# A change to a kernel

A Trainium2 kernel in raw Bass. Each change is traced through the code before it is run; then its result is given, and at the end why.

## The inputs

From the reference program:

~~~python
D_MODEL = 1024
BATCH = 1
SEQ = 512
DEPTH = 1
NORM_EPS = 1e-6
N_MOD = 6
RW_HEADS = 8
RW_HEAD_DIM = 64
RW_WIDTH = RW_HEADS * RW_HEAD_DIM
RW_DECAY_LORA = 64
RW_AAA_LORA = 64
RW_GATE_LORA = 128
RW_GN_EPS = 64e-5
RW_COLS = 3 * RW_WIDTH + RW_DECAY_LORA + RW_AAA_LORA + RW_GATE_LORA
NSA_HEADS = 8
NSA_KV_GROUPS = 2
NSA_HPG = NSA_HEADS // NSA_KV_GROUPS
NSA_HEAD_DIM = 64
NSA_WIDTH = NSA_HEADS * NSA_HEAD_DIM
NSA_KV_WIDTH = NSA_KV_GROUPS * NSA_HEAD_DIM
NSA_N_BRANCH = 3
NSA_COLS = NSA_WIDTH + 6 * NSA_KV_WIDTH + NSA_N_BRANCH * NSA_HEADS
CMP_LEN = 32
CMP_STRIDE = 16
CMP_RATIO = CMP_LEN // CMP_STRIDE
CMP_HIDDEN = 256
SEL_BLK = 64
SEL_RATIO = SEL_BLK // CMP_STRIDE
SEL_TOPN = 16
WINDOW = 512
Q_BLK = 128
ROPE_THETA = 10000.0
MASK_NEG = -1e30
SEL_FORCE = 1e9
N_BRANCHES = 2
MERGE_COLS = N_BRANCHES * D_MODEL
IN_COLS = RW_COLS + NSA_COLS + MERGE_COLS
N_EXPERT_GROUPS = 4
EXPERTS_PER_GROUP = 8
N_EXPERTS = N_EXPERT_GROUPS * EXPERTS_PER_GROUP
~~~

The reference program's inputs, by name, type and shape:

~~~text
x: float32 [1, 512, 1024]
c: float32 [1, 1024]
w_ada: float32 [1, 1024, 6144]
b_ada: float32 [1, 6144]
norm_mix_g: float32 [1, 1024]
w_in: float32 [1, 1024, 5144]
rwkv_mu: float32 [1, 1792]
rwkv_w0: float32 [1, 512]
rwkv_w2: float32 [1, 64, 512]
rwkv_a0: float32 [1, 512]
rwkv_a2: float32 [1, 64, 512]
rwkv_g2: float32 [1, 128, 512]
rwkv_kk: float32 [1, 512]
rwkv_ka: float32 [1, 512]
rwkv_rk: float32 [1, 8, 64]
rwkv_ln_w: float32 [1, 512]
rwkv_ln_b: float32 [1, 512]
cmp_pe_k: float32 [1, 32, 64]
cmp_w1_k: float32 [1, 2048, 256]
cmp_w2_k: float32 [1, 256, 64]
cmp_pe_v: float32 [1, 32, 64]
cmp_w1_v: float32 [1, 2048, 256]
cmp_w2_v: float32 [1, 256, 64]
p_rwkv: float32 [1, 512, 1024]
p_nsa: float32 [1, 512, 1024]
w_out: float32 [1, 1024, 1024]
norm_ffn_g: float32 [1, 1024]
w_router_grp: float32 [1, 1024, 4]
b_router_grp: float32 [1, 4]
w_router_exp: float32 [1, 1024, 32]
b_router_exp: float32 [1, 32]
moe_w_gate: float32 [1, 32, 1024, 512]
moe_w_up: float32 [1, 32, 1024, 512]
moe_w_down: float32 [1, 32, 512, 1024]
norm_final_g: float32 [1024]
~~~

## The kernel

This version passes the check below. Parts that the changes do not touch are left out, as marked.

~~~python
from contextlib import ExitStack
import numpy as np
import concourse.bass as bass
from concourse import mybir
P = 128
D = 1024
T = 512
NT = T // P
KD = D // P
RW = 512
HEADS = 8
HD = 64
# ... lines 13 to 17 left out
IN_COLS = GATE0 + 2 * D
# ... lines 19 to 22 left out
EH = 512
HALF = P // 2
NPAIR = E // 2
OVER = 2 * T // HALF - 1
NBLK = NPAIR + OVER
# ... lines 28 to 35 stand in the diff
I32 = mybir.dt.int32
U32 = mybir.dt.uint32
ALU = mybir.AluOpType
ACT = mybir.ActivationFunctionType
AX = mybir.AxisListType.X
def constants():
    f = np.float32
    i = np.arange(P)
    parts = {}
    parts["ident"] = np.eye(P)
    parts["incl"] = (i[:, None] <= i[None, :])
    parts["strict"] = (i[:, None] < i[None, :])
    half_of = np.arange(HD)
    for n in range(6):
        m = 1 << n
        same = (i[:, None] % HD // (2 * m)) == (half_of[None, :] // (2 * m))
        parts[f"lvl{n}"] = same & (i[:, None] % (2 * m) < m) & (half_of[None, :] % (2 * m) >= m)
    parts["lvlid"] = i[:, None] % HD == half_of[None, :]
    head_of = np.arange(RW) // HD
    parts["headsums"] = (head_of.reshape(CT, P).T[:, :, None] == np.arange(HEADS)).reshape(P, CT * HEADS)
    parts["headspread"] = (i[:, None] == head_of[None, :])
    parts["headsel"] = (i[:, None] // HD == np.arange(2)[None, :])
    parts["causal"] = np.where(i[None, :] <= i[:, None], 0.0, NEG)
    parts["ones"] = np.ones((P, P))
# ... lines 60 to 66 left out
    parts["ccos"] = np.tile(cos[end].T, (4, 1)) * f(0.5)
    parts["csin"] = np.concatenate([-sin[end].T, sin[end].T] * 2) * f(0.5)
    seen = np.concatenate([end, [T]])[None, :] <= np.arange(T)[:, None]
    parts["cmask"] = tile(np.where(seen, 0.0, NEG))
    parts["cseen"] = tile(seen.any(1, keepdims=True).astype(f))
    parts["expert"] = np.broadcast_to(np.arange(E), (P, E))
    parts["expert_down"] = np.broadcast_to(E - np.arange(E), (P, E))
    parts["group_down"] = np.broadcast_to(NG - np.arange(NG), (P, NG))
    parts["group_down_of"] = np.broadcast_to(NG - np.arange(E) // EG, (P, E))
    parts["iota"] = np.broadcast_to(i, (P, P))
    parts["place"] = i[:, None]
    parts["tile_of"] = np.broadcast_to(np.tile(np.arange(NT), 2), (P, 2 * NT))
    late = lambda k: 2 if k == "headspread" else 1 if k.startswith("lvl") else 0
    at, cols, n, common = {}, [], 0, 0
    for k in sorted(parts, key=late):
        at[k] = (n, n + parts[k].shape[1])
        n += parts[k].shape[1]
        common = common if late(k) else n
        cols.append(parts[k].astype(f))
    return np.concatenate(cols, 1), at, common
def stream_units(A):
    ada = A["w_ada"][0].rearrange("(p k) n -> p k n", k=KD)
    win = A["w_in"][0].rearrange("(p k) n -> p k n", k=KD)
    units = []
    def ada_unit(u):
        units.append((f"ada{u}", [(0, P, (KD, 512), ada[:, :, 512 * u:512 * u + 512])]))
# ... lines 93 to 100 stand in the diff
    ada_unit(5)
    win_unit("zr3", 1536, 256)
    ada_unit(6)
    win_unit("q", NSA0, 512)
    ada_unit(7)
    win_unit("kcvc", NSA0 + 512, 256)
    ada_unit(8)
    win_unit("kv", NSA0 + 768, 512)
    for u in (9, 10, 11):
        ada_unit(u)
    for j in range(2):
        for b in range(2):
            win_unit(f"zg{b}{j}", GATE0 + D * b + 512 * j, 512)
    for name in ("k", "v"):
        units.append((f"w1{name}", [(0, P, (16, 256), A[f"cmp_w1_{name}"][0].rearrange("(l q) f -> q l f", q=P))]))
    units.append(("p_rwkv", [(0, P, (4, D), A["p_rwkv"][0].rearrange("(j p) n -> p j n", j=4))]))
    p_nsa = A["p_nsa"][0].rearrange("(g j d) n -> g d j n", g=2, j=4)
    units.append(("p_nsa", [(HD * g, HD, (4, D), p_nsa[g]) for g in range(2)]))
    wo = A["w_out"][0].rearrange("(p k) n -> p k n", k=KD)
    for h in range(2):
        units.append((f"wo{h}", [(0, P, (4, D), wo[:, 4 * h:4 * h + 4, :])]))
    return units
def build(nc, A, out):
    consts_np, at, NC = constants()
    units = stream_units(A)
    index = {name: n for n, (name, _) in enumerate(units)}
    NU = len(units)
# ... lines 128 to 134 stand in the diff
    fills[R2 - 1] += 1
    fills[0] += 1
    with ExitStack() as top:
        stage_sems = []
        def sem(name):
            stage_sems.append(nc.alloc_semaphore(name))
            return stage_sems[-1]
# ... lines 142 to 151 left out
        cst = sb("cst", [P, NC])
        ones_bf = sb("ones_bf", [P, P], BF16)
        strict_bf = sb("strict_bf", [P, P], BF16)
        mod = sb("mod", [P, 6, D])
        ps = top.enter_context(nc.psum_tensor("ps", [P, 8, 512], F32))
        gates_dram = nc.dram_tensor("gates_dram", [2, T, D], F32).ap()
        u2_dram = nc.dram_tensor("u2_dram", [T, D], F32).ap()
        y_dram = nc.dram_tensor("y_dram", [NBLK * P, D], F32).ap()
        def C(name):
            a, b = at[name]
            return cst[:, a:b]
# ... lines 163 to 168 stand in the diff
            return ring_slot(where[index[name]])[:, 0:k * n].rearrange("p (k n) -> p k n", k=k)
        def need(eng, name):
            n = index[name]
            eng.wait_ge(unit_in[where[n]], arrived[n])
        def give_back(eng, name):
            eng.sem_inc(unit_free[where[index[name]]], 1)
        def load_units(eng, first, last):
# ... lines 176 to 184 stand in the diff
        class Chain:
            def __init__(self, eng, s):
                self.eng, self.s, self.n = eng, s, 0
            def __call__(self, ins):
# ... lines 189 to 191 left out
        def norm_mod(ctx, tag, src, u, uT, g_row, junk, shift, scale, keep_rows):
            s_sq, s_sc, s_rt, s_u, s_uT, s_ev, s_row = (sem(f"{tag}_{x}") for x in
# ... lines 194 to 199 left out
            def square(eng, i):
                if i:
                    eng.wait_ge(s_sq, i)
                eng.activation(junk, src[:, i, :], ACT.Square, accum_out=ss[:, i:i + 1]).then_inc(s_sq, 1)
            def mean(eng, a, b):
                eng.wait_ge(s_sq, b)
                eng.tensor_scalar(ms[:, a:b], ss[:, a:b], 1.0 / D, 1e-6, ALU.mult, ALU.add).then_inc(s_sc, b - a)
# ... lines 207 to 231 left out
            def evacuate(eng, i):
                for b in range(2):
                    eng.wait_ge(s_uT, 2 * i + b + 1)
                    eng.activation(uT[:, 4 * b:4 * b + 4, P * i:P * i + P],
                                   ps[:, (2 * i + b) % 4, :].rearrange("p (k t) -> p k t", k=4),
                                   ACT.Copy).then_inc(s_ev, 1)
# ... lines 238 to 263 left out
        early = alloc(attn, "early", [P, 2 * NT * (P + 1) + 2 * T])
# ... lines 265 to 268 left out
        csil = alloc(stage1, "csil", [P, KD])
# ... lines 270 to 276 left out
        acc = alloc(stage1, "acc", [P, 2, 512])
# ... lines 278 to 291 left out
        hx, h1, h2, h3 = (acc[:, 0, P * n:P * n + 4 * NCMP] for n in range(4))
        hidk = acc[:, 1, 0:4 * NCMP].rearrange("p (t g n) -> p t g n", t=2, g=2)
        hidv = vrep[:, :].rearrange("p (t g j n) -> p t g j n", t=2, g=2, j=4)
        kr = [acc[:, 1, P + 32 * n:P + 32 * n + NCMP] for n in range(2)]
# ... lines 296 to 307 left out
        s_c, s_h, s_small = sem("s_c"), sem("s_h"), sem("s_small")
        s_csig, s_dve, s_bf, s_par, s_parT = sem("s_csig"), sem("s_dve"), sem("s_bf"), sem("s_par"), sem("s_parT")
        s_acc, s_modp, s_mod, s_zp, s_ze, s_zbz, s_shift = (sem(f"s_{x}") for x in
            "acc modp mod zp ze zbz shift".split())
        c_ld, c_pe, c_kc, c_blk, c_g1, c_th, c_h, c_kT, c_dve, c_v0 = (
            sem(f"c_{n}") for n in "ld pe kc blk g1 th h kT dve v0".split())
        s_gd = [sem(f"s_gd{n}") for n in range(2)]
        (w_ld, w_th, w_kk, w_sq, w_ss, w_lp, w_e, w_rk, w_use, w_b, w_A, w_rn, w_pool, w_job,
# ... lines 316 to 321 stand in the diff
        ztiles += [("q", "q", i, 0) for i in range(NT)]
        ztiles += [("T", "kcvc", ZT_TILES + t, P * t) for t in range(2)]
        ztiles += [("kv", "kv", i, 0) for i in range(NT)]
        ztiles += [("gl", None, i, 0) for i in range(NT)]
        zg0 = len(ztiles)
        ztiles += [("zg", f"zg{b}{j}", i, 0) for j in range(2) for b in range(2) for i in range(NT)]
        last_of = {u: n for n, (_, u, _, _) in enumerate(ztiles) if u}
        ada_at, u = [], 4
        for _, name, _, _ in ztiles:
            ada_at.append([])
            while u < 12 and index[f"ada{u}"] < (index[name] if name else NU) + RP - 1:
                ada_at[-1].append(u)
# ... lines 334 to 339 left out
        job_at = {(kind, c): k for k, (_, kind, c) in enumerate(jobs)}
        by_act = [sum(kind in "HVWAU" for _, kind, _ in jobs[:k + 1]) for k in range(len(jobs))]
        by_dve = [sum(kind in "SBPKC" for _, kind, _ in jobs[:k + 1]) for k in range(len(jobs))]
        def jobs_after(n, kinds):
            return [(k, kind, c) for k, (at_, kind, c) in enumerate(jobs) if at_ == n and kind in kinds]
        def side(k):
            return ps[:, 6 + k % 2, :]
        scan_at, outs_at, exp_at = ({a: c for c, a in enumerate(t)} for t in
                                    ((18, 20, 22, 28), (19, 21, 23, 29), (18, 20, 22, 28)))
        with nc.Block() as block:
            @block.sync
# ... lines 351 to 360 stand in the diff
                for parity in range(2):
                    for g in range(2):
                        sp.dma_start(kc2[HD * parity:HD * parity + HD, :, g, 0:T - parity],
                                     kcvc[HD * g:HD * g + HD, :, parity:T]).then_inc(c_kc, 16)
                load_units(sp, index["w1k"], index["w1v"] + 1)
# ... lines 366 to 368 left out
            def _(pool):
                link = Chain(pool, w_pool)
                pool.dma_start(gcol[:, :], A["norm_mix_g"][0].rearrange("(p k) -> p k", k=KD)).then_inc(s_small, 16)
                pool.dma_start(bcol[:, :, :], A["b_ada"][0, 0:2 * D].rearrange("(s p k) -> p s k", s=2, k=KD))\
# ... lines 373 to 375 left out
                row = 0
                for name in ("rwkv_mu", "rwkv_w0", "rwkv_a0", "rwkv_kk", "rwkv_ka"):
                    v = A[name].rearrange("a (t p) -> (a t) p", p=P)
                    pool.dma_start(parr[row:row + v.shape[0], :], v).then_inc(s_par, 16)
# ... lines 380 to 388 stand in the diff
                pool.dma_start(lora[0:HD, :], A["rwkv_w2"][0]).then_inc(w_ld, 16)
                pool.dma_start(lora[HD:P, :], A["rwkv_a2"][0]).then_inc(w_ld, 16)
                for n, name in enumerate(("k", "v")):
                    pool.dma_start(pe_rows[:, n, :], A[f"cmp_pe_{name}"][0].rearrange("(l q) d -> l (q d)", q=2))\
# ... lines 393 to 413 left out
                for i in range(NT):
                    pool.wait_ge(s_ze, 21 + i)
                    for b in range(2):
                        k = kv[:, i, 256 * b:256 * b + 128].rearrange("p (h d) -> p h d", d=32)
                        kh = kv[:, i, 256 * b:256 * b + 128].rearrange("p (g c d) -> p g c d", c=2, d=32)
                        t, s_ = (rope_k[:, x_, :].rearrange("p (h d) -> p h d", d=32) for x_ in range(2))
# ... lines 420 to 423 left out
                        link(pool.tensor_tensor(s_, k, sin, ALU.mult))
# ... lines 425 to 429 left out
                for n in range(2):
                    for half in range(2):
                        for g in range(2):
                            src = kc2[:, n, g, :].rearrange("p (m r x) -> p r m x", r=8, x=2)
                            link(pool.tensor_tensor(blk[n][:, 8 * half:8 * half + 8, g, :],
                                                    src[:, :, half:half + NCMP, 0],
                                                    peT[:, n, 8 * half:8 * half + 8].unsqueeze(2)
                                                    .to_broadcast([P, 8, NCMP]), ALU.add))
                    pool.sem_inc(c_blk, 1)
                pool.wait_ge(c_ld, 96)
            @block.scalar
            def _(act):
                act.wait_ge(s_c, 32)
                act.activation(csig[:, :], crow[:, :], ACT.Sigmoid).then_inc(s_csig, 1)
                act.wait_ge(s_h, 16)
                for i in range(NT):
                    if i:
                        act.wait_ge(x_sq, i)
# ... lines 448 to 453 stand in the diff
                    act.wait_ge(x_T, n + 1)
                    act.activation(uT[:, 4 * b:4 * b + 4, P * i:P * i + P],
                                   ps[:, n % 4, :].rearrange("p (k t) -> p k t", k=4), ACT.Copy).then_inc(x_ev, 1)
                act.wait_ge(s_parT, 1)
                act.activation(par[:, :], ps[:, 6, 0:34], ACT.Copy).then_inc(s_mod, 1)
                nshift = 0
                for n, (kind, _, i, _) in enumerate(ztiles):
                    act.wait_ge(s_zp, n + 1)
                    src = ps[:, n % 4, :]
# ... lines 463 to 471 left out
                    elif kind == "gl":
                        dst, src = glog[:, i, :], ps[:, n % 4, 0:24]
# ... lines 474 to 482 left out
                    act.activation(dst, src, ACT.Sigmoid if kind == "zg" else ACT.Copy).then_inc(s_ze, 1)
# ... lines 484 to 503 left out
                    for k, kind, c in jobs_after(n, "HVWA"):
# ... lines 505 to 507 left out
                        elif kind == "V":
                            act.activation(vt[:, :, P * c:P * c + P], side(k).rearrange("p (i d) -> p i d", i=NT),
                                           ACT.Copy).then_inc(w_jobA, 1)
# ... lines 511 to 519 left out
                    if n in exp_at:
# ... lines 521 to 526 left out
                        act.activation(ee[:, :], logp[:, :], ACT.Exp, scale=DK).then_inc(w_e, 1)
                        lp = chunks(logp[:, :])
                        act.activation(chunks(ei[:, :]), lp[:, :, 1:], ACT.Exp, scale=-DK).then_inc(w_e, 1)
                        act.activation(e0s[:, c % 2, :], lp[:, :, 0], ACT.Exp, scale=-DK).then_inc(w_e, 1)
                    for u in ada_later[n]:
                        act.wait_ge(s_modp, u + 1)
                        act.activation(mod[:, u // 2, 512 * (u % 2):512 * (u % 2) + 512], ps[:, 4 + u % 2, :],
                                       ACT.Copy).then_inc(s_mod, 1)
                for n in range(2):
                    act.wait_ge(c_g1, n + 1)
                    act.activation(h2, h1, ACT.Tanh, scale=float(np.sqrt(2 / np.pi))).then_inc(c_th, 1)
            @block.vector
            def _(dve):
# ... lines 540 to 545 stand in the diff
                    a = acc[:, u % 2, :]
# ... lines 547 to 565 stand in the diff
                dve.wait_ge(s_small, 48)
                dve.wait_ge(s_modp, 4)
                link(dve.tensor_tensor(scol[:, :, :], ps[:, 4, 0:2 * KD].rearrange("p (s k) -> p s k", s=2), bcol[:, :, :],
                                       ALU.add))
                link(dve.scalar_tensor_tensor(scol[:, 1, :], scol[:, 1, :], 1.0, gcol[:, :], ALU.add, ALU.mult))
                dve.sem_inc(s_mod, 4)
                dve.wait_ge(x_ev, 2 * NT)
# ... lines 573 to 577 left out
                def scan_and_key(c):
                    dve.wait_ge(w_jobA, by_act[job_at["W", c]])
                    for i in range(NT):
                        link(dve.tensor_tensor_scan(wtab[:, P * i:P * i + P], C("ones"),
# ... lines 582 to 588 left out
                    dve.sem_inc(w_lp, 1)
# ... lines 590 to 608 left out
                def compressed_hidden(k, c):
                    pp = side(k)[:, 0:4 * NCMP]
                    if c == 0:
                        dve.wait_ge(s_modp, 12)
# ... lines 613 to 616 left out
                    dve.sem_inc(w_jobD, 1)
# ... lines 618 to 638 left out
                for n in range(len(ztiles) + 1):
                    kind, name, i, _ = ztiles[n] if n < len(ztiles) else ("end", None, 0, 0)
# ... lines 641 to 651 left out
                    if n == 10:
                        dve.wait_ge(w_jobA, by_act[job_at["H", 0]])
                        link(dve.tensor_scalar(norms[:, :], norms[:, :], 1e-12, None, ALU.max))
                        dve.reciprocal(norms[:, :], norms[:, :]).then_inc(w_rn, 1)
                    for k, what, c in jobs_after(n - 1, "SBPKC"):
                        dve.wait_ge(w_job, k + 1)
                        if what == "P":
# ... lines 659 to 661 left out
                            dve.sem_inc(c_pe, 1)
# ... lines 663 to 675 left out
                    for u in ada_at[n] if n < len(ztiles) else ():
                        ada(u)
                    if zg0 + 4 <= n < zg0 + 4 + NT:
# ... lines 679 to 682 left out
                        t, s_ = (v.rearrange("p (h d) -> p h d", d=32) for v in (zd[:, 0:512], wtab[:, :]))
# ... lines 684 to 687 left out
                        link(dve.tensor_tensor(s_, x_, sin, ALU.mult))
# ... lines 689 to 691 left out
            def _(pe):
                pe.wait_ge(s_const, 16)
                pe.wait_ge(s_c, 32)
                def spread_mod(u):
                    pe.wait_ge(s_acc, u + 1)
                    pe.wait_ge(s_mod, max(u, 5))
# ... lines 698 to 721 stand in the diff
                            pe.wait_ge(w_jobD, by_dve[k - 2])
                        else:
                            pe.wait_ge(w_jobA, by_act[k - 2])
                    if kind == "S":
                        pe.wait_ge(w_rn, 1)
                        ins = pe.matmul(side(k), spread[:, P * c:P * c + P], norms[:, :], start=True, stop=True)
                    elif kind == "V":
                        pe.wait_ge(s_shift, 9 + c)
                        for i in range(NT):
                            ins = pe.transpose(side(k)[:, P * i:P * i + P], vT[:, c, P * i:P * i + P], C("ident"))
# ... lines 732 to 735 left out
                    elif kind == "P":
                        pe.wait_ge(c_ld, 96)
                        for n_ in range(2):
                            ins = pe.transpose(side(k)[:, 16 * n_:16 * n_ + 16], pe_rows[:, n_, :], C("ident")[0:16, 0:16])
                    elif kind == "K":
                        w1 = "w1" + "kv"[c]
                        need(pe, w1)
                        pe.wait_ge(c_blk, c + 1)
                        for t in range(2):
                            for l in range(16):
                                ins = pe.matmul(side(k)[:, 2 * NCMP * t:2 * NCMP * (t + 1)],
                                                slot(w1, 16, 256)[:, l, P * t:P * t + P],
# ... lines 748 to 762 left out
                                                start=(t == 0), stop=(t == 1))
                    else:
                        pe.wait_ge(w_rk, c + 1)
                        for i in range(NT):
# ... lines 767 to 798 stand in the diff
                                            start=(k == 0), stop=(k == KD - 1))
                        elif kind == "gl":
                            ins = pe.matmul(ps[:, n % 4, 0:24], uT[:, k, P * i:P * i + P], wgl[:, k, :],
                                            start=(k == 0), stop=(k == KD - 1))
                        else:
                            w = slot(name, KD, 512)[:, k, :]
# ... lines 805 to 808 left out
                    if name and last_of[name] == n:
                        pe.wait_ge(s_zp, n + 1)
                        give_back(pe, name)
                    for u in ada_later[n]:
                        spread_mod(u)
                    if 6 <= n < 6 + CT:
# ... lines 815 to 821 left out
                        if c == CT - 1:
                            pe.wait_ge(w_ss, CT)
                            pe.sem_inc(w_job, 1)
# ... lines 825 to 844 left out
        (a_bf, a_qT, a_q, a_kT, a_k, a_sc, a_dve, a_cad, a_csub, a_cex, a_cp, a_cT, a_cTe, a_S, a_mx, a_ex, a_rc, a_scl, a_TR,
         a_evD, a_evA, a_PV, a_o, a_oe) = (
            sem(f"a_{n}") for n in ("bf qT q kT k sc dve cad csub cex cp cT cTe S mx ex rc scl TR "
# ... lines 848 to 850 left out
        GI = NI // CT
# ... lines 852 to 854 left out
        with nc.Block() as block:
            @block.sync
            def _(sp):
                load_units(sp, index["w1v"] + 1, index["wo0"])
            @block.gpsimd
            def _(pool):
                for t in range(NI):
                    j, i, _ = items[t]
# ... lines 863 to 870 left out
            def _(dve):
                link = Chain(dve, a_dve)
                dve.tensor_copy(causal_bf[:, :], C("causal")).then_inc(a_bf, 1)
                dve.tensor_copy(ident_bf[:, :], C("ident")).then_inc(a_bf, 1)
# ... lines 875 to 884 left out
                def compressed(step):
                    for g in range(2):
                        if step == 0:
# ... lines 888 to 891 left out
                            dve.sem_inc(a_cad, 1)
# ... lines 893 to 906 left out
                for t in range(NI + LAG):
# ... lines 908 to 913 left out
                    if 1 <= t <= NI:
                        dve.wait_ge(a_ex, t)
                        dve.reciprocal(rsum[:, (t - 1) % 4, :], rsum[:, (t - 1) % 4, :]).then_inc(a_rc, 1)
# ... lines 917 to 925 left out
            def _(act):
                for i in range(NT):
                    act.wait_ge(a_qT, i + 1)
                    act.activation(qT[:, :, P * i:P * i + P], ps[:, i, :].rearrange("p (j t) -> p j t", j=CT),
                                   ACT.Copy, scale=HD ** -0.5).then_inc(a_q, 1)
                for t in range(NI + LAG + 2):
# ... lines 932 to 945 left out
                    if 0 <= e < NI and e % 2 == 1:
# ... lines 947 to 949 left out
                        act.activation(probT[e % 2][:, :, 0:rows_of(e)], ps[:, 4:6, 0:rows_of(e)], ACT.Copy).then_inc(a_evA, 1)
                    if t == 7:
                        act.wait_ge(a_cT, 1)
                        act.activation(pcT[:, :, :], ps[:, 4:6, :], ACT.Copy).then_inc(a_cTe, 1)
                    o = (t - LAG - 1) // GI - 1
                    if o >= 0 and (t - LAG - 1) % GI == 0:
                        act.wait_ge(a_o, o + 1)
                        act.activation(ynT[:, o, :], ps[:, 6 + o % 2, :], ACT.Copy).then_inc(a_oe, 1)
            @block.tensor
            def _(pe):
                ident = C("ident")
# ... lines 961 to 1001 left out
                def weighted(t):
                    j, i, b = items[t]
                    evicted(t)
                    first, last = t % GI == 0, t % GI == GI - 1
# ... lines 1006 to 1053 left out
        q_ld, q_z, q_yc, q_sq, q_v, q_s, q_yb, q_done = (sem(f"q_{n}") for n in "ld z yc sq v s yb done".split())
# ... lines 1055 to 1110 left out
        g_gr, g_ge, g_ldA, g_ldP, g_xf0, g_xt0, g_x0, g_x0e, g_lm, g_t1, g_t1e, g_x, g_xe, g_xt, g_xte = (
            sem(f"g_{n}") for n in "gr ge ldA ldP xf0 xt0 x0 x0e lm t1 t1e x xe xt xte".split())
        g_t2, g_t2e, g_x2, g_x2e = (sem(f"g_{n}") for n in "t2 t2e x2 x2e".split())
        g_kb, g_kbe, g_w, g_we, g_u, g_ue, g_y, g_ye, g_s, g_se, g_dve, g_pool = (
            sem(f"g_{n}") for n in "kb kbe w we u ue y ye s se dve pool".split())
# ... lines 1116 to 1131 left out
        with nc.Block() as block:
            @block.sync
            def _(sp):
# ... lines 1135 to 1139 left out
            def _(pool):
                link = Chain(pool, g_pool)
                link(pool.memset(zeros[:, :], 0.0))
                pool.dma_start(y_dram[NPAIR * P:, :].rearrange("(b p) d -> p b d", p=P),
                               zeros[:, :].unsqueeze(1).to_broadcast([P, OVER, D])).then_inc(q_z, 16)
# ... lines 1145 to 1173 left out
            def _(dve):
# ... lines 1175 to 1200 left out
                def w_out(c):
# ... lines 1202 to 1205 left out
                    dve.sem_inc(g_we, 1)
                def state_out(c):
# ... lines 1208 to 1217 left out
                    dve.sem_inc(g_se, 1)
# ... lines 1219 to 1258 left out
            def _(act):
                def lower(c):
# ... lines 1261 to 1264 left out
                    act.activation(ld[c % 2][r, :, :, :], gb[c % 2][r, :, :, 1, 0:HD], ACT.Copy).then_inc(g_ldA, 1)
                lower(0)
                lower(1)
                for k in range(2):
                    for q_ in range(2):
                        act.wait_ge(g_x0, 2 * k + q_ + 1)
                        act.activation(xm[q_][:, :, :, :], wide8(2 + q_), ACT.Copy).then_inc(g_x0e, 1)
                    for n in range(1, NLV + 1):
                        for q_ in range(2):
                            act.wait_ge(g_x, nth(k, q_, n))
                            act.activation(xm[q_][:, :, :, :], wide8(2 + q_), ACT.Copy).then_inc(g_xe, 1)
                            act.wait_ge(g_xt, nth(k, q_, n))
                            if n < NLV:
                                act.activation(xt[q_][:, :, :, :], wide8(4 + q_), ACT.Copy).then_inc(g_xte, 1)
# ... lines 1279 to 1291 left out
                    for c in (2 * k, 2 * k + 1):
                        for m in range(2):
                            act.wait_ge(g_kb, 2 * c + m + 1)
                            act.activation(kb[:, m, :], ps[:, 6 + m, :], ACT.Copy).then_inc(g_kbe, 1)
                        act.wait_ge(g_u, c + 1)
                        act.activation(usb, ps[:, 2, :].rearrange("p (h d) -> p h d", h=HEADS), ACT.Copy).then_inc(g_ue, 1)
# ... lines 1298 to 1310 left out
            def _(pe):
                ident = C("ident")
                ar = zrT[:, :, :].rearrange("p t (c n) -> p t c n", c=NT)
                def gram(c, of, m, banks):
                    for j in range(2):
                        ct = 2 * m + j
                        for p_ in range(2):
                            r = halves[p_]
                            src = bt[r, ct, P * c:P * c + P] if of == "b" else zrT[r, 4 + ct, P * c:P * c + P]
# ... lines 1320 to 1391 left out
                def recur(c):
# ... lines 1393 to 1400 left out
                    for m in range(2):
                        for ct in range(CT):
                            src = (zrT[:, 4 + ct, P * c:P * c + P], bt[:, ct, P * c:P * c + P])[m]
# ... lines 1404 to 1449 left out
        q_g, q_fin, q_dve, q_pool = (sem(f"q_{n}") for n in "g fin dve pool".split())
        with nc.Block() as block:
            @block.gpsimd
            def _(pool):
                norm_bonus(pool, Chain(pool, q_pool), NT - 1)
            @block.scalar
            def _(act):
# ... lines 1457 to 1459 left out
            def _(dve):
# ... lines 1461 to 1475 left out
            def _(pe):
# ... lines 1477 to 1505 left out
        (m_yT, m_yTe, m_p, m_mg, m_mT, m_mTe, m_o, m_h, m_dve, m_h0, m_g, m_wr, m_lg) = (
            sem(f"m_{n}") for n in "yT yTe p mg mT mTe o h dve h0 g wr lg".split())
        m_gt = [sem(f"m_gt{n}") for n in range(2)]
# ... lines 1509 to 1540 left out
        r_a, r_b, r_e, r_oh, r_rk, r_dve, r_at, r_tab, r_sl, r_ov, r_row = (
            sem(f"r_{n}") for n in "a b e oh rk dve at tab sl ov row".split())
# ... lines 1543 to 1547 left out
        x_in = [sem(f"x_in{q_}") for q_ in range(2)]
        y_st = [sem(f"y_st{q_}") for q_ in range(2)]
        e_idx, e_xT, e_xe, e_g, e_sl, e_u, e_hd, e_hT, e_he, e_d, e_y = (
            sem(f"e_{n}") for n in "idx xT xe g sl u hd hT he d y".split())
        v_ld, v_idx, v_x, v_xT, v_xe, v_g, v_sl, v_hd, v_hT, v_he, v_d, v_y, v_st, v_seen = (
            sem(f"v_{n}") for n in "ld idx x xT xe g sl hd hT he d y st seen".split())
# ... lines 1554 to 1568 left out
        def load_expert(eng, kind, b):
            for half in range(2):
                s_, turns = place_of(kind, b, half)
# ... lines 1572 to 1579 left out
                else:
                    eng.wait_ge(unit_free[s_], turns + fills[s_])
                e_ = 2 * b + half
                src = dn[e_] if kind == "d" else gu["gu".index(kind)][e_]
                eng.dma_start(expert_slot(s_, 4 if kind == "d" else KD), src).then_inc(unit_in[s_], 16)
        def need_expert(eng, kind, b):
            out = []
            for half in range(2):
                s_, turns = place_of(kind, b, half)
                eng.wait_ge(unit_in[s_], 16 * turns + (total[s_] + 16))
                out.append(expert_slot(s_, 4 if kind == "d" else KD))
            return out
        def expert_done(eng, kind, b):
            for half in range(2):
                eng.sem_inc(unit_free[place_of(kind, b, half)[0]], 1)
        def wait(eng, s_, v):
            if v > 0:
                eng.wait_ge(s_, v)
# ... lines 1598 to 1605 left out
        f_in = [sem(f"f_in{n}") for n in range(2 * NT)]
        f_ld, f_eps, f_h, f_sq, f_rt, f_o, f_out, f_dve = (sem(f"f_{n}") for n in "ld eps h sq rt o out dve".split())
        out_t = out[0].rearrange("(i p) d -> i p d", p=P)
        with nc.Block() as block:
            @block.sync
            def _(sp):
# ... lines 1612 to 1632 left out
                def first():
                    sp.wait_ge(e_d, 2 * NPAIR)
                def body(v):
# ... lines 1636 to 1640 left out
                    sp.sem_inc(v_seen, 1)
# ... lines 1642 to 1650 left out
            def _(pool):
# ... lines 1652 to 1676 left out
                def first():
                    pool.wait_ge(e_xT, NPAIR)
                def body(v):
                    pool.tensor_copy(idx[:, 0:1], slots[:, bass.ds(v + NPAIR, 1)]).then_inc(v_idx, 1)
                    pool.wait_ge(v_idx, v + 1)
                    pool.sem_inc(v_seen, 1)
# ... lines 1683 to 1687 left out
                    pool.sem_inc(v_seen, 1)
# ... lines 1689 to 1699 left out
            def _(act):
# ... lines 1701 to 1725 left out
                def finish(b):
                    act.wait_ge(e_hT, b + 1)
                    wait(act, e_d, 2 * b)
                    act.activation(hdT, ps[:, 6, :].rearrange("p (j t) -> p j t", j=4), ACT.Copy).then_inc(e_he, 1)
# ... lines 1730 to 1734 left out
                def first():
# ... lines 1736 to 1751 left out
            def _(dve):
# ... lines 1753 to 1764 left out
                dve.sem_inc(unit_free[R2 - 1], 1)
# ... lines 1766 to 1824 left out
                link(dve.tensor_tensor_scan(ovi[:, :], C("ones")[:, 0:E], nov[:, :], 0.0, ALU.mult, ALU.add))
# ... lines 1826 to 1895 left out
                def first():
# ... lines 1897 to 1929 left out
            def _(pe):
                ident = C("ident")
                for n in range(NT):
                    src = yr(n)
# ... lines 1934 to 1937 left out
                def turned(m):
                    for b in range(2):
# ... lines 1940 to 1943 left out
                        src = mg[:, m, :].rearrange("t (p k) -> t k p", k=KD)
# ... lines 1945 to 1964 left out
                pe.sem_inc(unit_free[0], 1)
# ... lines 1966 to 2013 left out
                def tokens(b):
                    pe.wait_ge(x_in[b % 2], 16 * (b // 2) + 16)
                    wait(pe, e_xe, b)
                    src = xg[:, b % 2, :].rearrange("t (p k) -> t k p", k=KD)
# ... lines 2018 to 2033 left out
                def hidden(b):
                    pe.wait_ge(e_hd, b + 1)
                    wait(pe, e_he, b)
                    src = hd.rearrange("t (p j) -> t j p", j=4)
# ... lines 2038 to 2063 left out
                def first():
                    pe.wait_ge(e_y, 2 * NPAIR)
                    pe.wait_ge(e_xe, NPAIR)
                def body(v):
                    pe.wait_ge(v_x, 16 * v + 16)
                    src = xg[:, 0, :].rearrange("t (p k) -> t k p", k=KD)
# ... lines 2070 to 2080 left out
                    src = hd.rearrange("t (p j) -> t j p", j=4)
# ... lines 2082 to 2095 left out
def kernel(**inputs):
# ... lines 2097 to 2102 left out
    for name in _INS:
        a = _np.ascontiguousarray(inputs[name])
        arrays[f"in_{name}_dram"] = a
        aps[name] = nc.dram_tensor(f"in_{name}_dram", a.shape, _mybir.dt.from_np(a.dtype), kind="ExternalInput").ap()
    table = constants()[0]
    arrays["consts_dram"] = table
    aps["consts"] = nc.dram_tensor("consts_dram", table.shape, _mybir.dt.float32, kind="ExternalInput").ap()
# ... lines 2110 to 2113 left out
~~~

## The check

Each version is built for the chip and then run in the instruction-level simulator with its race detector on. The run must end, and the outputs must be finite and agree with the reference within bounds. A version can fail by a data race, a semaphore race, a deadlock, NaN or inf, wrong values, a read of memory that it has not written, or a refusal by the build. The simulator fills memory that was never written with NaN and refuses most reads of bytes that still belong to an earlier tile.

## Change 1, to the kernel above

~~~diff
--- before.py
+++ after.py
@@ -28,8 +28,8 @@
 R = 9
 R2 = 6
 RP = 3
+FRONT = 5
 SLOT = 4096
-PE_ROWS = 3
 NEG = -1e30
 F32 = mybir.dt.float32
 BF16 = mybir.dt.bfloat16
@@ -93,8 +93,8 @@
     def win_unit(name, c0, n):
         units.append((name, [(0, P, (KD, n), win[:, :, c0:c0 + n])]))
     for u in range(4):
-        ada_unit(u)
-    win_unit("zr0", 0, 512)
+        units.append((f"ada{u}", [(0, P, (1, 2 * D), ada[:, 2 * u + h:2 * u + h + 1, 0:2 * D]) for h in range(2)]))
+    units.append(("zr0", [(0, P, (4, 512), win[:, 4 * h:4 * h + 4, 0:512]) for h in range(2)]))
     win_unit("zr1", 512, 512)
     ada_unit(4)
     win_unit("zr2", 1024, 512)
@@ -128,7 +128,7 @@
     where = [n % RP for n in range(NU - 2)] + [RP, RP + 1]
     total, arrived, fills, turn_of = [0] * R, [], [0] * R, []
     for n, (_, parts) in enumerate(units):
-        total[where[n]] += 16 * len(parts)
+        total[where[n]] += 16 * len(parts) if n >= FRONT else 0
         arrived.append(total[where[n]])
         turn_of.append(fills[where[n]])
         fills[where[n]] += 1
@@ -163,6 +163,7 @@
         unit_in = [nc.alloc_semaphore(f"unit_in{s}") for s in range(R)]
         unit_free = [nc.alloc_semaphore(f"unit_free{s}") for s in range(R)]
         s_const = sem("s_const")
+        s_part = [sem(f"s_part{n}") for n in range(2 * FRONT)]
         def ring_slot(s_):
             return ring[:, s_, :] if s_ < RP else more[0][:, s_ - RP, :] if s_ < R2 else more[s_ - R2 + 1]
         def slot(name, k, n):
@@ -176,9 +177,13 @@
             for n in range(first, last):
                 if turn_of[n]:
                     eng.wait_ge(unit_free[where[n]], turn_of[n])
-                for p0, np_, (k, w), src in units[n][1]:
-                    eng.dma_start(ring_slot(where[n])[p0:p0 + np_, 0:k * w].rearrange("p (k n) -> p k n", k=k), src)\
-                       .then_inc(unit_in[where[n]], 16)
+                at_ = 0
+                for m, (p0, np_, (k, w), src) in enumerate(units[n][1]):
+                    landed = s_part[2 * n + m] if n < FRONT else unit_in[where[n]]
+                    eng.dma_start(ring_slot(where[n])[p0:p0 + np_, at_:at_ + k * w].rearrange("p (k n) -> p k n", k=k), src)\
+                       .then_inc(landed, 16)
+                    if n < FRONT:
+                        at_ += k * w
         def warm(pe, n=8):
             for _ in range(n):
                 pe.matmul(ps[:, 7, :], C("ident"), cst[:, 0:T], start=True, stop=True)
@@ -316,6 +321,8 @@
          w_jobA, w_jobD) = (
             sem(f"w_{n}") for n in "ld th kk sq ss lp e rk use b A rn pool job jobA jobD".split())
         junk1 = ps[:, 6:8, :].rearrange("p b n -> p (b n)")
+        s_ak, s_pk, s_csil = sem("s_ak"), sem("s_pk"), sem("s_csil")
+        acc1 = early[:, 0:2 * D]
         x_sq, x_ms, x_rt, x_rs, x_sc, x_T, x_ev, s_u1 = (sem(f"x_{n}") for n in "sq ms rt rs sc T ev u1".split())
         xss, xms, xrt, xrs = (n1s[:, n, :] for n in range(4))
         ztiles = [("T", f"zr{t // 4}", t, P * (t % 4)) for t in range(ZT_TILES)]
@@ -351,10 +358,9 @@
             def _(sp):
                 sp.dma_start(crow[:, :], A["c"][0].rearrange("(p k) -> p k", k=KD)).then_inc(s_c, 16)
                 sp.dma_start(bada[:, :], A["b_ada"].rearrange("a (u n) -> (a u) n", n=512)).then_inc(s_c, 16)
-                load_units(sp, 0, 1)
+                sp.dma_start(cst[:, :], A["consts"][:, 0:NC]).then_inc(s_const, 16)
                 sp.dma_start(x, A["x"][0].rearrange("(i p) d -> p i d", p=P)).then_inc(s_h, 16)
-                sp.dma_start(cst[:, :], A["consts"][:, 0:NC]).then_inc(s_const, 16)
-                load_units(sp, 1, index["w1k"])
+                load_units(sp, 0, index["w1k"])
                 sp.wait_ge(w_use, CT)
                 sp.wait_ge(w_b, CT)
                 sp.wait_ge(s_ze, 20)
@@ -380,9 +386,6 @@
                     row += v.shape[0]
                 pool.dma_start(parr[row:row + CT, :], A["rwkv_rk"][0].rearrange("(t h) d -> t (h d)", h=2))\
                     .then_inc(s_par, 16)
-                pool.wait_ge(x_rs, 1)
-                for i in range(NT):
-                    pool.tensor_scalar(x[:, i, :], x[:, i, :], xrs[:, i:i + 1], None, ALU.mult).then_inc(x_sc, 1)
                 pool.wait_ge(x_ev, 2 * NT)
                 pool.dma_start(late[:, :], A["consts"][:, NC:NC + NL]).then_inc(w_ld, 16)
                 pool.dma_start(spread[:, :], A["consts"][0:HEADS, NC + NL:NC + NL + RW]).then_inc(w_ld, 16)
@@ -448,6 +451,9 @@
                     act.activation(junk1, x[:, i, :], ACT.Square, accum_out=xss[:, i:i + 1]).then_inc(x_sq, 1)
                 act.wait_ge(x_ms, 1)
                 act.activation(xrt, xms, ACT.Sqrt).then_inc(x_rt, 1)
+                act.wait_ge(x_rs, 1)
+                for i in range(NT):
+                    act.activation(x[:, i, :], x[:, i, :], ACT.Copy, scale=xrs[:, i:i + 1]).then_inc(x_sc, 1)
                 act.wait_ge(s_const, 16)
                 for n in range(2 * NT):
                     i, b = n // 2, n % 2
@@ -540,6 +546,7 @@
                 link = Chain(dve, s_dve)
                 dve.wait_ge(s_csig, 1)
                 link(dve.tensor_tensor(csil[:, :], crow[:, :], csig[:, :], ALU.mult))
+                dve.sem_inc(s_csil, 1)
                 def ada(u):
                     need(dve, f"ada{u}")
                     w = slot(f"ada{u}", KD, 512)
@@ -547,19 +554,26 @@
                     if u >= 2:
                         dve.wait_ge(s_modp, u - 1)
                     link(dve.tensor_scalar(a, w[:, 0, :], csil[:, 0:1], None, ALU.mult))
-                    for k in range(1, KD - PE_ROWS if u == 3 else KD):
+                    for k in range(1, KD):
                         link(dve.scalar_tensor_tensor(a, w[:, k, :], csil[:, k:k + 1], a, ALU.mult, ALU.add))
-                        if u == 1 and k == 3:
-                            dve.wait_ge(x_rt, 1)
-                            dve.reciprocal(xrs, xrt).then_inc(x_rs, 1)
-                    if u != 3:
-                        give_back(dve, f"ada{u}")
+                    give_back(dve, f"ada{u}")
                     dve.sem_inc(s_acc, 1)
-                ada(0)
-                dve.wait_ge(x_sq, NT)
-                dve.tensor_scalar(xms, xss, 1.0 / D, 1e-6, ALU.mult, ALU.add).then_inc(x_ms, 1)
-                for u in range(1, 4):
-                    ada(u)
+                for k in range(KD):
+                    dve.wait_ge(s_part[k], 16)
+                    w = slot(f"ada{k // 2}", 2, 2 * D)[:, k % 2, :]
+                    if k == 0:
+                        dve.tensor_scalar(acc1[:, :], w, csil[:, 0:1], None, ALU.mult).then_inc(s_ak, 1)
+                    else:
+                        n = D if k % 2 else 2 * D
+                        dve.wait_ge(s_ak, k)
+                        dve.scalar_tensor_tensor(acc1[:, 0:n], w[:, 0:n], csil[:, k:k + 1], acc1[:, 0:n], ALU.mult, ALU.add)\
+                            .then_inc(s_ak, 1)
+                    if k == 1:
+                        dve.wait_ge(x_sq, NT)
+                        dve.tensor_scalar(xms, xss, 1.0 / D, 1e-6, ALU.mult, ALU.add).then_inc(x_ms, 1)
+                        dve.wait_ge(x_rt, 1)
+                        dve.reciprocal(xrs, xrt).then_inc(x_rs, 1)
+                dve.sem_inc(s_acc, 4)
                 dve.wait_ge(s_const, 16)
                 dve.tensor_copy(ones_bf[:, :], C("ones")).then_inc(s_bf, 1)
                 dve.tensor_copy(strict_bf[:, :], C("strict")).then_inc(s_bf, 1)
@@ -698,24 +712,39 @@
                     pe.matmul(ps[:, 4 + u % 2, :], C("ones"), acc[:, u % 2, :], start=True, stop=False)
                     pe.matmul(ps[:, 4 + u % 2, :], C("ident")[0:12, u:u + 1].to_broadcast([12, P]), bada[:, :],
                               start=False, stop=True).then_inc(s_modp, 1)
-                def column_mod(u):
+                def column(u, k, lhs, rhs, first, last):
                     r = slice(HD * (u % 2), HD * (u % 2) + HD)
-                    def column(k, lhs, rhs, first, last):
-                        return pe.matmul(ps[r, 4, KD * (u // 2) + k:KD * (u // 2) + k + 1], lhs, rhs,
-                                         start=(first and u < 2 and k == 0), stop=(last and u >= 2 and k == KD - 1))
-                    if u == 3:
-                        need(pe, "ada3")
-                        w = slot("ada3", KD, 512)
-                        for kk in range(KD - PE_ROWS, KD):
-                            for k in range(KD):
-                                column(k, w[:, kk, k::KD], csil[:, kk:kk + 1], False, False)
-                    pe.wait_ge(s_acc, u + 1)
+                    return pe.matmul(ps[r, 4, KD * (u // 2) + k:KD * (u // 2) + k + 1], lhs, rhs, start=first, stop=last)
+                def column_rows(u):
+                    pe.wait_ge(s_part[2 * u + 1], 16)
+                    w = slot(f"ada{u}", 2, 2 * D)[:, 1, :]
                     for k in range(KD):
-                        ins = column(k, acc[:, u % 2, k::KD], C("ones")[:, 0:1], True, True)
-                    ins.then_inc(s_modp, 1)
-                    if u == 3:
-                        pe.wait_ge(s_modp, 4)
-                        give_back(pe, "ada3")
+                        for h in range(2):
+                            ins = column(2 + h, k, w[:, D + 512 * h + k:D + 512 * h + 512:KD], csil[:, 2 * u + 1:2 * u + 2],
+                                         u == 0 and k == 0, False)
+                    ins.then_inc(s_pk, 1)
+                def ada_back(u):
+                    pe.wait_ge(s_pk, u + 1)
+                    pe.wait_ge(s_ak, 2 * u + 2)
+                    give_back(pe, f"ada{u}")
+                def column_sums():
+                    pe.wait_ge(s_acc, 4)
+                    for s_ in range(2):
+                        for k in range(KD):
+                            for h in range(2):
+                                ins = column(2 * s_ + h, k, acc1[:, D * s_ + 512 * h + k:D * s_ + 512 * h + 512:KD],
+                                             C("ones")[:, 0:1], False, s_ == 1 and k == KD - 1)
+                        ins.then_inc(s_modp, 2)
+                def x_turned(i):
+                    pe.wait_ge(x_sc, i + 1)
+                    xv = x[:, i, :].rearrange("t (p k) -> t k p", k=KD)
+                    for b in range(2):
+                        n = 2 * i + b
+                        if n >= 4:
+                            pe.wait_ge(x_ev, n - 3)
+                        for k in range(4):
+                            ins = pe.transpose(ps[:, n % 4, P * k:P * k + P], xv[:, 4 * b + k, :], C("ident"))
+                        ins.then_inc(x_T, 1)
                 def side_job(k, kind, c):
                     if k >= 2:
                         if jobs[k - 2][1] in "SBPKC":
@@ -767,32 +796,38 @@
                             ins = pe.matmul(side(k)[:, 2 * i:2 * i + 2], tmp[:, c % 2, P * i:P * i + P], C("headsel"),
                                             start=True, stop=True)
                     ins.then_inc(w_job, 1)
-                column_mod(0)
+                for _ in range(6):
+                    pe.matmul(ps[:, 5, :], C("ident"), cst[:, 0:T], start=True, stop=True)
+                pe.wait_ge(s_csil, 1)
+                column_rows(0)
+                ada_back(0)
                 pe.wait_ge(s_par, 96)
                 pe.wait_ge(x_sq, NT)
                 pe.transpose(ps[:, 6, 0:34], parr[:, :], C("ident")[0:34, 0:34]).then_inc(s_parT, 1)
-                for n in range(2 * NT):
-                    i, b = n // 2, n % 2
-                    pe.wait_ge(x_sc, i + 1)
-                    if n >= 4:
-                        pe.wait_ge(x_ev, n - 3)
-                    xv = x[:, i, :].rearrange("t (p k) -> t k p", k=KD)
-                    for k in range(4):
-                        ins = pe.transpose(ps[:, n % 4, P * k:P * k + P], xv[:, 4 * b + k, :], C("ident"))
-                    ins.then_inc(x_T, 1)
-                for u in range(1, 4):
-                    column_mod(u)
+                x_turned(0)
+                x_turned(1)
+                column_rows(1)
+                ada_back(1)
+                x_turned(2)
+                x_turned(3)
+                column_rows(2)
+                ada_back(2)
+                column_rows(3)
+                column_sums()
+                ada_back(3)
                 pe.wait_ge(x_ev, 2 * NT)
                 pe.wait_ge(s_small, 48)
                 pe.wait_ge(s_mod, 5)
                 for n, (kind, name, i, c0) in enumerate(ztiles):
-                    if name:
+                    if name and name != "zr0":
                         need(pe, name)
                     if n >= 4:
                         pe.wait_ge(s_ze, n - 3)
                     for k in range(KD):
                         if n == 0:
                             pe.wait_ge(s_u1, k + 1)
+                            if k % 4 == 0:
+                                pe.wait_ge(s_part[2 * index["zr0"] + k // 4], 16)
                         if kind == "T":
                             w = 256 if name in ("zr3", "kcvc") else 512
                             ins = pe.matmul(ps[:, n % 4, :], slot(name, KD, w)[:, k, c0:c0 + P], uT[:, k, :],
~~~

### Trace

1. The diff in order:
   - Constants: `FRONT = 5` is added and `PE_ROWS` dropped.
   - Units: ada0..3 become two row parts each (rows 2u and 2u+1, columns 0:2048). zr0 becomes two four-row parts.
   - `total` skips units below 5.
   - `s_part` has 10 semaphores. `load_units` lands front parts on `s_part[2n+m]` at offset `at_`.
   - New `s_ak`, `s_pk`, `s_csil`, and `acc1 = early[:, 0:2048]`.
   - SP: consts load before x.
   - Scaling of x moves from Pool to ACT.
   - DVE: a k-loop into `acc1` replaces `ada(0..3)`.
   - PE: `column_rows`, `ada_back`, `column_sums`, `x_turned`, and six warming matmuls into bank 5.
   - The zr0 waits change.

2. Unit indices and slots. With RP = 3, ada0..3 sit in slots 0,1,2,0, zr0 in slot 1, zr1 in slot 2 and ada4 in slot 0. Part m of unit n lands on `s_part[2n+m]`, so row k is `s_part[k]`, and zr0 uses 8 and 9, the last of ten. Offsets are 0 and 2048 for ada (1×2048 each, 4096 = SLOT) and 0 and 2048 for zr0 (4×512 each). `slot("ada0", 2, 2*D)` and `slot("zr0", KD, 512)` agree with that layout.

3. Are the ring counts still consistent? `total[...] += 16 * len(parts) if n >= FRONT else 0` parses as a conditional over the whole right side. The first five units add 0, and their `unit_in` gets no increment. zr1 in slot 2 then expects 16 and ada4 in slot 0 expects 16, which their own loads supply. `need` for zr0 is skipped by `name != "zr0"`, replaced by waits on `s_part[8]` at k=0 and `s_part[9]` at k=4. Later zr0 tiles follow on the same PE stream.

4. Can the ring block? SP loads n=3 after `unit_free[0] >= 1`, from `ada_back(0)`. That needs `s_pk >= 1` and `s_ak >= 2`. DVE reaches s_ak 2 at k=1, before its wait on `x_sq`. x is issued by SP before the ring loads, so ACT can square it. DVE then gives x_ms, ACT gives x_rt, DVE gives x_rs, and ACT scales and gives x_sc. PE first needs x_sc in `x_turned(0)`, after `ada_back(0)`. `ada_back(1)` needs s_ak 4, rows 2 and 3, loaded without a free wait. Turns n=4 and 5 use `ada_back(1)` and `(2)`; n=6 needs `unit_free[0] >= 2`, from `ada_back(3)`. No cycle appears.

5. x on ACT. Is the in-place scale ordered after the squares? `x_ms` comes from DVE after `x_sq >= 4`, so all squares are complete. `act.wait_ge(x_rs, 1)` covers xrs. PE reads x only after `x_sc >= i+1`. For n=4, PE waits x_ev 1 before rewriting bank 0. Pool no longer touches x here and still waits `x_ev` 8.

6. Arithmetic of the split. DVE at even k updates 2048 columns, at odd k only 0:1024. PE adds odd rows for columns 1024:2048 using `csil[:, 2u+1:2u+2]`. Each of eight rows is counted once in both halves. The slice from D+512h+k to D+512h+512 by 8 has 64 entries, matching the 64 output partitions. Channel 512h+8p+k reaches partition 64h+p, column k, as the `(p k)` bias layout needs.

7. PSUM flags in bank 4. `first` is true for k=0, u=0, once for each h, on partitions 0:64 and 64:128. Each clears the bits of its own two quadrants. Columns 9..15 and later 0..7 find clear bits and overwrite, and 9..15 then accumulate, as the Trainium skill's PSUM page describes for matmuls without first_mm. The h=1 clear does not touch h=0's quadrants. Bank 5 warming precedes `spread_mod(5)` on PE. Bank 6 is written after `x_sq >= 4`, when ACT's junk1 is complete.

8. Counts afterwards. `ins.then_inc(s_modp, 2)` sits in the `s_` loop and runs twice, giving 4, which DVE awaits before scol. `s_acc` rises by 4, so `ada(4)` makes 5, matching `spread_mod(4)`.

9. csil. DVE uses `link(...)` then `dve.sem_inc(s_csil, 1)`. Chain's body is left out, but it carries a semaphore and a count, and completed chains elsewhere precede `sem_inc`. PE waits `s_csil`.

10. acc1's extent: `early` has 2·4·129+1024 = 2056 columns, so 2048 fit. Which other names share it is on left-out lines, so nothing rests on that.

11. acc1's updates. At k the code runs `dve.wait_ge(s_ak, k)`, then the operation with `.then_inc(s_ak, 1)`. At k=1 it waits for 1, at k=4 for 4, at k=7 for 7. Thus operations 0..6 are complete before operation 7 is issued. Operation 7 writes `acc1[:, 0:1024]` and raises s_ak to 8 on completion.

12. What orders operation 7 before PE's read? After the loop comes `dve.sem_inc(s_acc, 4)`, with no `dve.wait_ge(s_ak, 8)` between. The removed `ada` ended its writes in `link(...)` before `dve.sem_inc(s_acc, 1)`. The Trainium skill's PSUM page says a trailing sequencer increment can fire when earlier engine instructions are merely dispatched, and is no completion signal. The code treats `sem_inc` this way too: `pe.wait_ge(s_zp, n + 1)` stands before `give_back(pe, name)`.

13. Does PE wait elsewhere? Before `column_sums` it passed `ada_back(2)`, which asks `s_ak >= 6`. `column_rows(3)` waits only `s_part[7]`. `column_sums` waits `s_acc >= 4`, then with s_=0 reads `acc1[:, 512h+k : 512h+512 : 8]`, exactly the columns operation 7 writes. The wait for `s_ak` 8 is in `ada_back(3)`, after `column_sums`. So the DVE write and PE read of acc1[:, 0:1024] are unordered. No later wait can repair that pair.

14. Remaining places. `ada_back(3)` protects slot 0 properly. `ada(4)` writes acc[:, 0] after `s_modp >= 3`, which means 4. Nothing else printed fails.

15. Weighing: ring counts, flags and layout close, and no deadlock is seen. The missing wait between the k=7 accumulation and `sem_inc(s_acc, 4)` leaves a DVE write against PE reads in SBUF on every schedule. The forecast is a data race on acc1. Stale shift values could follow, but the race would be met first.

Verdict before the run: it fails with a data race (chance of passing: 6 in 100).

### Result

The version failed with a data race.

~~~text
RaceCondition: Single-core race (core 0)
READ(early) without proper synchronization with prior op WRITE(early) which is DVE instruction #11, but this READ is only synchronized with DVE instructions through #10.
Prior Instruction I-572 : DVE TensorScalarPtr wait:S[s_ak]>=7 out=[dt.float32@early_set:[[2056, 128], [1, 1024]]] in=[dt.float32@ring_set+2048:[[12288, 128], [1, 1024]], dt.float32@csil_set+7:[[8, 128], [1, 1]], dt.float32@early_set:[[2056, 128], [1, 1024]]] op0=AluOpType.mult reverse0=False op1=AluOpType.add reverse1=False apply_transpose=False is_tensor_scalar_addr=False is_scalar_tensor_tensor=True is_tensor_tensor_scan=False negate_second_output=False  update:S[s_ak]++1
Current Instruction I-1183 :  PE Matmult wait:S[s_acc]>=4 out=[dt.float32@ps_set+2048:[[4096, 64], [1, 1]]] in=[dt.float32@cst_set+546:[[1361, 128], [1, 1]], dt.float32@early_set:[[2056, 128], [8, 64]]] start_tensor_calc=False stop_tensor_calc=False tile_size=(128, 64) tile_position=(0, 0) 
~~~

## Trying a fix

Step 12 found this fault. I-572 is the k=7 update, waiting `s_ak` 7 and writing `early` columns 0 to 1023; I-1183 reads them after `s_acc` 4. The repair must make DVE await `s_ak` 8 before `sem_inc(s_acc, 4)`, covering every `column_sums` read.

~~~diff
--- before.py
+++ after.py
@@ -574,4 +574,5 @@
                         dve.wait_ge(x_rt, 1)
                         dve.reciprocal(xrs, xrt).then_inc(x_rs, 1)
+                dve.wait_ge(s_ak, KD)
                 dve.sem_inc(s_acc, 4)
                 dve.wait_ge(s_const, 16)
~~~

Eight updates each raise `s_ak` by one, so the wait for KD is satisfiable from DVE's own stream and needs nothing from PE. The increment of `s_acc` then follows the completed sums, and the reads in `column_sums` are ordered behind it. No count or space changes. The remaining risk is a second fault that the race hid, most likely another user of `early` on left-out lines; the printed waits and flags otherwise close. Chance of passing: 88 in 100.

The patched version passed the check.

The run confirms that waiting for `s_ak` KD before `dve.sem_inc(s_acc, 4)` closes the race, and no second fault showed; the patched version was not run on a chip. The patch cures the fault and keeps all of the change. It gives up only letting DVE run on to its next instructions, such as the `ones_bf` copy, while the k=7 update is still in flight. No other printed place needs the same mend. Two sentences of the try were too strong. The eight updates do need PE: rows 6 and 7 are loaded into slot 0 only after `ada_back(0)`, which awaits `s_ak` 2, so the added wait asks nothing more of PE than the updates do. DVE is also not the only place for the wait, since PE could await `s_ak` 8 before the reads in `column_sums`.

## Why change 1 failed

The deciding rule is on the Trainium skill's PSUM page: a trailing sequencer increment signals dispatch, not completion. A wait at the head of each update proves only the updates before it, so no wait covered the last one before the signal.

In the earlier passing kernel each sum ended in `link(...)` before its increment; the body of `Chain` is left out. By that page a chip could read stale shift sums too (not run).

The trace in hindsight. Steps 12 and 13 decided it.

Step 12 is false in "The removed `ada`": `def ada(u)` stays and still serves units 4 to 11; its calls for 0 to 3 went.

These numbers hold on recount: 2056 columns of `early`, `s_modp` 2 then 4, `s_ak` 6 at `ada_back(2)`, `unit_free[0]` 2 for n=6. Step 9 rested on the left-out body of `Chain`, and step 10 left the sharing of `early` open. The pass of the patched version settles these, and the flag, ring and deadlock doubts, for the simulator only. The trace named no second fault, and the run showed none.

To carry over. Where a standalone `sem_inc` announces a buffer, check that the last write, too, is waited for, before the increment or by the reader, or that an explicit drain stands before the increment, or that the last write carries the increment itself; a wait at the head of each operation covers only its predecessors.
